# A change to a kernel

A Trainium2 kernel in raw Bass. Each change is traced through the code before it is run; then its result is given, and at the end why.

## The inputs

From the reference program:

~~~python
D_MODEL = 1024
BATCH = 1
SEQ = 256
DEPTH = 2
N_A = DEPTH // 2
N_B = DEPTH - N_A
N_META = 16
A_EXPAND = 128
A_HEADS = D_MODEL // A_EXPAND
A_DV = D_MODEL // A_HEADS
A_CHUNK = 64
B_HEADS = 16
B_HDIM = D_MODEL // B_HEADS
Q_BLOCK = 128
FG_BIAS_INIT = 2.0
D_FF = ((8 * D_MODEL // 3 + 63) // 64) * 64
CONV_W = 3
EPS = 1e-6
N_MIXERS = 2
N_GDN_LAYERS = (DEPTH + N_MIXERS - 1) // N_MIXERS
N_MLA_LAYERS = DEPTH // N_MIXERS
GDN_HEADS = 8
GDN_HEAD_DIM = 128
GDN_KEY_DIM = GDN_HEADS * GDN_HEAD_DIM
GDN_VALUE_DIM = GDN_HEADS * GDN_HEAD_DIM
GDN_CONV = 4
GDN_CHUNK = 64
GDN_IN = 2 * GDN_KEY_DIM + 2 * GDN_VALUE_DIM + 2 * GDN_HEADS
MLA_HEADS = 8
MLA_NOPE = 128
MLA_ROPE = 64
MLA_V = 128
MLA_Q_RANK = 384
MLA_KV_RANK = 256
MLA_IN = MLA_Q_RANK + MLA_KV_RANK + MLA_ROPE
ROPE_THETA = 10000.0
D_FF_2 = ((8 * D_MODEL + 3 * 256 - 1) // (3 * 256)) * 256
N_MOD = 6
_drawn_inputs = setup_inputs
def setup_inputs(seed=0):
    out = dict(first_inputs(seed))
    for name, value in second_inputs(seed + 1).items():
        if name != "x":
            out[name + "_2"] = value
    return out
def setup_inputs(seed=0):
    import zlib
    import numpy as np
    out = dict(_drawn_inputs(seed))
    spreads = {}
    factors = {'ada_b_2': 4.253,
     'norm_mix_g_2': 7.288,
     'norm_ffn_g_2': 5.751,
     'gdn_norm_g_2': 8.0,
     'mla_q_norm_g_2': 8.0,
     'mla_kv_norm_g_2': 8.0,
     'mla_w_uq_2': 2.704}
    for name, (base, spread) in spreads.items():
        noise = np.random.default_rng([zlib.crc32(name.encode()), seed]).standard_normal(out[name].shape)
        drawn = base * np.exp(spread * noise) if base else spread * noise
        out[name] = __import__('jax').numpy.asarray(drawn.astype(out[name].dtype))
    for name, factor in factors.items():
        out[name] = (out[name] * factor).astype(out[name].dtype)
    return out
~~~

## The kernel

This version passes the check below. Parts that the changes do not touch are left out, as marked.

~~~python
from contextlib import ExitStack
import concourse.bass as bass
from concourse import mybir
F32 = mybir.dt.float32
F32R = mybir.dt.float32r
ALU = mybir.AluOpType
ACT = mybir.ActivationFunctionType
AX = mybir.AxisListType
P = 128
D = 1024
KD = D // P
META = 16
SEQ = 256
T1 = META + SEQ
HEADS = 8
FOX_HEADS = 16
FF_TILES = 22
HALF_FF = FF_TILES // 2
CONV_LEAD = 2
EPS = 1e-6
# ... lines 21 to 62 left out
        self.sem = ctx.enter_context(nc.semaphore(name))
        self.base = 0
    def at(self, n):
        return self.base + n
    def passed(self, n):
        self.base += n
def fused_model(nc, w, params_d, consts_d, hT_d, c_d, pos_d, out_d):
    with ExitStack() as ctx:
# ... lines 71 to 85 left out
        bank = [ctx.enter_context(nc.psum_tensor(f"bank{i}", [P, 512], F32)) for i in range(8)]
        sigs = {}
        def sig(name):
            if name not in sigs:
                sigs[name] = Signal(ctx, nc, name)
            return sigs[name]
        def par(name, i=0, n=1, p0=0, p1=P):
            if isinstance(i, int):
                return params[p0:p1, PCOL[name] + i:PCOL[name] + i + n]
            return params[p0:p1, bass.ds(i + PCOL[name], n)]
        def con(name, c0=0, n=None, p0=0, p1=P):
            n = dict(CONSTS)[name] - c0 if n is None else n
            return consts[p0:p1, CCOL[name] + c0:CCOL[name] + c0 + n]
        ident, ones = con("ident"), con("ones")
# ... lines 100 to 104 left out
        starts, at = {}, 0
# ... lines 106 to 114 left out
        def each(eng, lo, hi, body, head=2):
# ... lines 116 to 170 left out
                step(r, r % SLOTS, r // SLOTS)
# ... lines 172 to 178 stand in the diff
                    if halves:
# ... lines 180 to 258 left out
                def tensor(pe):
                    def step(r, s, turn):
# ... lines 261 to 270 left out
                        for t in range(tiles):
                            o = where(r, s, t)[:, 0:width]
                            for k in range(k_tiles):
                                b = slice((t * k_tiles + k) * P, (t * k_tiles + k + 1) * P)
                                xk = k0 + k
                                begin = xk == 0
                                end = xk == (FF_TILES if halves else k_tiles) - 1
# ... lines 278 to 284 stand in the diff
                                                 stop=end)
# ... lines 286 to 368 left out
        def copy_out(name, tiles, dst, tile0, width, func=ACT.Copy, scale=1.0):
# ... lines 370 to 516 left out
                    def norm(k):
                        dve.wait_ge(ready.sem, ready.at(k + 1))
                        dve.wait_ge(gated.sem, gated.at(k + 1))
                        dve.scalar_tensor_tensor(work[:, k, 0:width], work[:, k, 0:width], gain(k), head_sq[:, k, :],
                                                 ALU.mult, ALU.mult).then_inc(normed.sem, 1)
# ... lines 522 to 704 left out
                def tile_taken(eng, event):
                    eng.wait_ge(copied_out.sem, copied_out.at(turn[event] + 1))
# ... lines 707 to 1018 left out
                closing[tile("gate", 0)] = starts["fox_gate"][0]
                opening = {tile(x, 2 * g): starts[f"fox_{x}{g}"][0] for x in "qkv" for g in range(4)}
                opening[tile("gate", 0)] = starts["fox_gate"][0]
# ... lines 1022 to 1040 left out
                def tile_taken(eng, event):
                    if event in split_at:
                        eng.wait_ge(made_low.sem, made_low.at(split_at[event] + 1))
                    else:
                        eng.wait_ge(copied_out.sem, copied_out.at(copies[event] + 1))
# ... lines 1046 to 1066 left out
                            if event == tile("gate", 0):
# ... lines 1068 to 1279 left out
                            tile_taken(act, tile("gate", 0))
# ... lines 1281 to 1294 left out
                    pool.tensor_tensor(pick[:, :], con("ident", 0, FOX_HEADS), con("ident", 32, FOX_HEADS),
                                       ALU.add).then_inc(mask_made.sem, 1)
# ... lines 1297 to 1337 left out
                self.passed = passed
# ... lines 1339 to 1344 stand in the diff
                T = g.rearrange("p h (x c) -> p (h x) c", x=2)
                room = lambda i, p0=0, p1=40: g[p0:p1, i, :]
                kbe, kdec = work[:, :, 0:P], work[:, :, P:2 * P]
                v1, S1 = kbe, kdec
                ring = [std[:, 0:SEQ], rstd[:, 0:SEQ]]
                rows = sbuf(scope, "gate_rows", [P, SEQ])
# ... lines 1351 to 1355 left out
                LoT = sbuf(scope, "lo_t", [P, 2, 4, C])
                late_q = sbuf(scope, "late_queries", [P, H, C])
                G, B, R, BR = 0, 32, 64, 96
                grown, beta, lean = (tok[:, :, i:i + H] for i in (G, B, R))
                half_done, tapped, conved, g_made = sig("gdn_half_done"), sig("tapped"), sig("conved"), sig("gates_made")
                silued, k_sq, ss_done = sig("silued"), sig("k_squared"), sig("k_sq_summed")
# ... lines 1362 to 1383 stand in the diff
                closes = lambda x, m: x == "ab" or m % 2 == 1
# ... lines 1385 to 1389 left out
                def at(pos, kind, *args):
                    plan.append((round(pos, 3), len(plan), kind, args))
# ... lines 1392 to 1396 left out
                        at(i + 0.65, "hi", item_of_tile(*t))
                    if closes(*t):
                        at(i + 0.7, "lo", item_of_tile(*t), 0)
                        at(i + 1.25, "lo", item_of_tile(*t), 1)
                at(0.6, "read", "ab", 0)
                at(0.75, "gates")
                for m in range(H):
# ... lines 1404 to 1416 stand in the diff
                    at(max(16.6 + 0.25 * h, 18.3 if h == H - 1 else 0), "silu", "q", h)
                    at(17.7 + 0.4 * h, "score", h)
                    at(17.85 + 0.4 * h, "attn", h)
                    taken = max(17.6 + h, 18.1 + 0.4 * h)
# ... lines 1421 to 1444 stand in the diff
                    slot_before |= {a: mine[i - 1] if i else None for i, a in enumerate(mine)}
# ... lines 1446 to 1450 left out
                def tile_taken(eng, x, m):
                    if x == "ab":
                        eng.wait_ge(d_step.sem, d_step.at(1))
                    elif x == "g":
                        eng.wait_ge(g_made.sem, g_made.at(m + 1))
                    else:
                        eng.wait_ge(conved.sem, conved.at(3 * conv_at[x, m] + 3))
                def left(t, s, side):
                    return t.rearrange("p u (b two s) -> p (u b) two s", two=2, s=s)[:, :, side, :]
# ... lines 1460 to 1466 left out
                def tensor(pe):
                    def product_half(x, m, half):
                        r, i = item_of_tile(x, m), turn[x, m]
                        s, t = r % SLOTS, m % 2
# ... lines 1471 to 1479 stand in the diff
                                pe.wait_ge(entry.split.sem, entry.split.at(k_ + 1))
                            pe.matmul(o, w_hi[:, s, w_], x_hi[:, k_, :], start=k_ == 0, stop=False)
# ... lines 1482 to 1497 left out
                    def spread_rows(h):
                        if h == 0:
# ... lines 1500 to 1519 stand in the diff
                            pe.wait_ge(lt_made.sem, lt_made.at(h))
# ... lines 1521 to 1530 left out
                    def level_a(u, l):
                        pe.wait_ge(lo_made.sem, lo_made.at(nth["mask", (u, l)] + 1))
# ... lines 1533 to 1540 stand in the diff
                        last.then_inc(a_done.sem, 1)
                    def level_b(u, l):
# ... lines 1543 to 1556 stand in the diff
                            pe.wait_ge(kt_out.sem, kt_out.at(3 * H))
                        else:
                            pe.wait_ge(vt_out.sem, vt_out.at(2 * m))
                        for x in range(2):
                            last = pe.transpose(bank[3][:, x * P:(x + 1) * P], v[:, m, x * C:(x + 1) * C], ident)
                        last.then_inc(v_turned.sem, 1)
# ... lines 1563 to 1570 stand in the diff
                            c = slice(x * C, (x + 1) * C)
# ... lines 1572 to 1578 stand in the diff
                            pe.matmul(bank[4 + u][:, a * SEQ:a * SEQ + P], TT[:, 2 * h, :], v[:, h, 0:C], start=True,
# ... lines 1580 to 1582 left out
                        last.then_inc(r1.sem, 1)
# ... lines 1584 to 1598 left out
                    def outputs(u):
# ... lines 1600 to 1605 left out
                        for a in range(2):
                            h = 2 * u + a
                            o = bank[2][:, a * SEQ:(a + 1) * SEQ]
                            pe.matmul(o[:, 0:C], LT[:, 2 * h, :], k[:, h, 0:C], start=True, stop=True)
                            pe.matmul(o[:, C:2 * C], S1[:, h, :], late_q[:, h, :], start=True, stop=False)
# ... lines 1611 to 1627 stand in the diff
                            steps_[kind](*args)
                def flat(t, u):
                    return t[:, 4 * u:4 * u + 4, :].rearrange("p n c -> p (n c)")
                def vector(dve):
                    def read(x, m):
# ... lines 1633 to 1643 stand in the diff
                                if tap == 2:
# ... lines 1645 to 1663 left out
                            dve.tensor_tensor_scan(rows[G:G + H, c], con("ones", p1=H), room(3, 0, H)[:, c], 0.0, ALU.mult,
                                                   ALU.add).then_inc(d_step.sem, 1)
# ... lines 1666 to 1670 left out
                    def take_tok():
                        dve.wait_ge(rows_turned.sem, rows_turned.at(1))
                        dve.tensor_copy(tok[:, :, :], bank[2][:, 0:2 * P].rearrange("p (x c) -> p x c",
                                                                                   x=2)).then_inc(tok_made.sem, 1)
                        dve.wait_ge(tok_made.sem, tok_made.at(1))
                        dve.tensor_tensor(lean[:, :, :], tok[:, :, R:R + H], tok[:, :, G:G + H],
                                          ALU.subtract).then_inc(tok_made.sem, 1)
                        dve.wait_ge(a_step.sem, a_step.at(8))
# ... lines 1679 to 1693 stand in the diff
                    def attn(h):
                        dve.wait_ge(aq_done.sem, aq_done.at(h + 1))
                        dve.wait_ge(kt_out.sem, kt_out.at(3 * h + 3))
                        dve.tensor_tensor(k[:, h, :], bank[2][:, 0:SEQ], v[:, h, :], ALU.mult).then_inc(attned.sem, 1)
                        dve.tensor_tensor(late_q[:, h, :], late_q[:, h, :], q[:, h, C:2 * C], ALU.mult).then_inc(q_dec.sem, 1)
# ... lines 1699 to 1709 stand in the diff
                            "p (a c) -> p a c", a=2)).then_inc(r2_out.sem, 1)
                    def recur3(u):
                        dve.wait_ge(r3.sem, r3.at(u + 1))
                        dve.tensor_copy(v1[:, 2 * u:2 * u + 2, :], bank[4 + u][:, SEQ:SEQ + 2 * P].rearrange(
# ... lines 1714 to 1728 stand in the diff
                        dve.wait_ge(hi_split.sem, r + 1)
                        if half:
                            dve.wait_ge(lo_half.sem, lo_half.at(r - LEAD - first + 1))
                        last = dve.tensor_tensor(w_lo[:, r % SLOTS, c], raw[:, r % SLOTS, c],
                                                 w_hi[:, r % SLOTS, c].bitcast(F32), ALU.subtract)
                        last.then_inc((lo_split if half else lo_half).sem, 1)
                    dve.memset(norm_eps[:, :], EPS * P * EPS)
# ... lines 1736 to 1742 stand in the diff
                lo_half = sig("lo_half_split")
                def scalar(act):
                    def read(x, m):
# ... lines 1746 to 1755 stand in the diff
                        column = ("qkv".index(x) * H + m) * 4 + 3
                        act.activation({"k": k, "q": q, "v": v}[x][:, m, :], o, ACT.Copy,
                                       scale=par("gdn_conv", column)).then_inc(tapped.sem, 1)
# ... lines 1759 to 1770 left out
                    def roots():
                        act.wait_ge(ss_done.sem, ss_done.at(H))
                        act.wait_ge(d_step.sem, d_step.at(7))
                        act.activation(room(4, B, B + H), bank[3][B:B + H, 0:SEQ], ACT.Ln,
                                       bias=eps_col[B:B + H, 0:1]).then_inc(a_step.sem, 1)
                        act.wait_ge(d_step.sem, d_step.at(9))
                        act.activation(rows[BR:BR + H, :], room(5, B, B + H), ACT.Exp).then_inc(a_step.sem, 1)
                    def take_tok():
                        act.wait_ge(tok_made.sem, tok_made.at(1))
                        act.activation(beta[:, :, :], tok[:, :, B:B + H], ACT.Exp).then_inc(a_step.sem, 1)
# ... lines 1781 to 1804 stand in the diff
                            wait_b(act, *slot_before[u, l])
                        act.activation(LoT[:, u // 2, :, :], bank[4 + u][:, :].rearrange("p (n c) -> p n c", n=4),
                                       ACT.Copy).then_inc(lot_out.sem, 1)
                    def turn_v(m):
# ... lines 1809 to 1818 left out
                    def square_q(u):
                        act.wait_ge(r3.sem, r3.at(u + 1))
                        act.activation(flat(TT, u).rearrange("p (a t) -> p a t", a=2), q[:, 2 * u:2 * u + 2, :], ACT.Square,
                                       scale=float(P * EPS ** 0.5)).then_inc(q_sq.sem, 1)
                    def outputs(u):
                        act.wait_ge(o_done.sem, o_done.at(u + 1))
# ... lines 1825 to 1847 stand in the diff
                    act.wait_ge(conved.sem, conved.at(3 * len(conv_at)))
                    act.wait_ge(g_made.sem, g_made.at(H))
                    act.sem_inc(item_out.sem, len(names))
                def gpsimd(pool):
                    def square(m):
# ... lines 1853 to 1856 left out
                    def first_level(u):
                        n = slice(4 * u, 4 * u + 4)
                        pool.wait_ge(lt_made.sem, lt_made.at(2 * u + 2))
                        pool.tensor_tensor(TT[:, n, :], LT[:, n, :], con("levels", 0, P).unsqueeze(1).broadcast_to([P, 4, P]),
                                           ALU.mult).then_inc(tt_first.sem, 1)
                        pool.wait_ge(tt_first.sem, tt_first.at(2 * u + 1))
                        pool.tensor_tensor(TT[:, n, :], ident.unsqueeze(1).broadcast_to([P, 4, P]), TT[:, n, :],
                                           ALU.subtract).then_inc(tt_first.sem, 1)
                    def mask(u, l):
                        if slot_before[u, l]:
                            wait_a(pool, *slot_before[u, l])
# ... lines 1868 to 1883 stand in the diff
                def passed():
                    entry.passed()
# ... lines 1886 to 1899 stand in the diff
# ... lines 1900 to 1914 left out
        with ExitStack() as outer:
# ... lines 1916 to 1929 stand in the diff
            k_nope = sbuf(outer, "k_nope", [P, 2 * HEADS, SEQ])
            q_mla = sbuf(outer, "q_mla", [P, HEADS + HEADS // 2, SEQ])
# ... lines 1932 to 2012 left out
def attention(nc, sbuf, sig, bank, name, n_heads, dv, chunks, logits, v_tok, out, con, ident, row_add=None):
# ... lines 2014 to 2019 left out
    pt_off, at = {}, 0
# ... lines 2021 to 2178 left out
    tiles = [(part, t) for part, n in parts for t in range(n)]
# ... lines 2180 to 2253 left out
    def put(name, v, at=0):
# ... lines 2255 to 2287 left out
    row, col = np.arange(P)[:, None], np.arange(P)[None, :]
# ... lines 2289 to 2293 left out
    levels = [(row // (2 * s) == col // (2 * s)) & (row % (2 * s) < s) & (col % (2 * s) >= s)
              for s in (1, 2, 4, 8, 16, 32, 64)]
# ... lines 2296 to 2320 left out
~~~

## The check

Each version is built for the chip and then run in the instruction-level simulator with its race detector on. The run must end, and the outputs must be finite and agree with the reference within bounds. A version can fail by a data race, a semaphore race, a deadlock, NaN or inf, wrong values, a read of memory that it has not written, or a refusal by the build. The simulator fills memory that was never written with NaN and refuses most reads of bytes that still belong to an earlier tile.

## Change 1, to the kernel above

~~~diff
--- before.py
+++ after.py
@@ -172,7 +172,7 @@
         class Product:
             def __init__(self, name, tiles, k_tiles, x_hi, x_lo, cols, act_out=None, dve_out=None, pool_out=None,
                          halves=False, signals=(), dve_late=None, act_late=None, entry=None, sums=None,
-                         sqrt_next=False, room=None, room_free=None, room_ready=None, squares=None, x_ready=None, x_step=1):
+                         sqrt_next=False, room=None, room_free=None, room_ready=None, squares=None, x_ready=None, x_step=1, x_pair=1):
                 first, n, blocks = starts[name]
                 width = cols[1] - cols[0]
                 def where(r, s, t):
@@ -278,7 +278,7 @@
                                 if entry and isinstance(r, int) and r == first and t == 0:
                                     pe.wait_ge(entry.split.sem, entry.split.at(k + 1))
                                 if x_ready and isinstance(r, int) and r <= first + 1:
-                                    pe.wait_ge(x_ready.sem, x_ready.at(x_step * (xk + 1)))
+                                    pe.wait_ge(x_ready.sem, x_ready.at(x_step * (xk // x_pair + 1)))
                                 pe.matmul(o, w_hi[:, s, b], x_hi[:, xk, cols[0]:cols[1]], start=begin, stop=False)
                                 pe.matmul(o, w_hi[:, s, b], x_lo[:, xk, cols[0]:cols[1]], start=False, stop=False)
                                 last = pe.matmul(o, w_lo[:, s, b], x_hi[:, xk, cols[0]:cols[1]], start=False,
@@ -1339,6 +1339,7 @@
         class Gdn:
             def __init__(self, scope, qkvg, both, entry, x_hi, x_lo):
                 H, C, groups, levels = HEADS, P, 4, 7
+                GATES_HELD = 4
                 q, k, v, g = (qkvg[:, i * H:(i + 1) * H, :] for i in range(4))
                 LT, TT = both[:, 0, :, :], both[:, 1, :, :]
                 decay = lambda h: v[:, h, :].rearrange("p (x c) -> p x c", x=2)
@@ -1362,22 +1363,24 @@
                 a_step, d_step, p_step = sig("gdn_act"), sig("gdn_dve"), sig("gdn_pool")
                 rows_turned, tok_made = sig("rows_turned"), sig("tok_made")
                 spread, kb_made, decayed = sig("spread"), sig("kb_made"), sig("pair_decayed")
-                br_spread = sig("beta_spread")
+                arg_made, k_turned = sig("decay_arg"), sig("k_turned")
                 kt_out, paired, lt_made = sig("k_taken"), sig("paired"), sig("lt_made")
                 tt_first, t_turned, t_first = sig("tt_first"), sig("t_turned"), sig("t_first")
                 lo_made, a_done, lot_out = sig("level_masked"), sig("lo_t_done"), sig("lo_t_out")
-                b_done, t_new, tt_new = sig("delta_done"), sig("t_updated"), sig("tt_updated")
+                b_done, t_new, tt_turned, tt_out = sig("delta_done"), sig("t_updated"), sig("tt_turned"), sig("tt_out")
                 v_turned, vt_out, aq_done, attned, q_dec = (sig("v_turned"), sig("v_taken"), sig("attn_paired"),
                                                             sig("attn_made"), sig("q_decayed"))
                 r1, r1_out, r2, r2_out, r3, r3_out = (sig(n) for n in ("u0_w1", "u0_w1_out", "state_done", "state_out",
                                                                        "v1_done", "v1_out"))
                 o_done, o_out, q_sq, o_summed = sig("o_done"), sig("o_out"), sig("q_squared"), sig("o_summed")
+                g_silued = sig("gates_silued")
                 logged, ready, gated, normed = sig("head_logged"), sig("head_rstd"), sig("head_gated"), sig("head_normed")
                 high, o_split = sig("gdn_x_high"), sig("gdn_x_split")
-                self.split = o_split
+                self.split, self.rooted = o_split, ready
                 names = ["gdn_ab"] + [f"gdn_{x}{m}" for x in "kqvg" for m in range(4)]
                 first = starts["gdn_ab"][0]
                 final = first + len(names) - 1
+                banks = lambda i: bank[(0, 1, 4, 5, 6, 7)[i % 6] if i <= H else i % 2]
                 tiles = [("ab", 0)] + [(x, m) for x in "kqvg" for m in range(H)]
                 turn = {t: i for i, t in enumerate(tiles)}
                 item_of_tile = lambda x, m: first if x == "ab" else starts[f"gdn_{x}{m // 2}"][0]
@@ -1404,13 +1407,13 @@
                     at(1.6 + m, "read", "k", m)
                     at(2.2 + m, "silu", "k", m)
                     at(2.25 + m, "square", m)
-                    at(2.8 + m, "sum_k", m)
+                    at(4.3 + 6 * m / 7, "sum_k", m)
                     at(9.6 + m, "read", "q", m)
                 at(9.85, "roots")
                 at(11.6, "turn_rows")
                 at(11.7, "tok")
                 for h in range(H):
-                    s = 12.1 + 0.5 * h
+                    s = 12.4 + 0.5 * h
                     at(s, "spread", h)
                     at(s + 1.0, "pair", h)
                     at(s + 1.1, "couple", h)
@@ -1421,24 +1424,36 @@
                     at(taken, "read", "v", h)
                     at(taken + 0.7, "silu", "v", h)
                     at(taken + 1.6, "turn_v", h)
-                    at(max(25.6 + h, 26.3 + h // 2), "read", "g", h)
+                    at(25.6 + h, "read", "g", h)
+                    at(max(30.8 + 0.25 * h, 25.8 + h), "gate", h)
                 for u in range(groups):
-                    at(13.8 + u, "first", u)
-                    at(15.1 + u, "turn_t", u)
+                    at(14.1 + u, "first", u)
+                    at(14.9 + u, "turn_t", u)
                     for l in range(1, levels):
-                        s = 16.1 + u + 2 * (l - 1)
-                        at(s - 0.95, "mask", u, l)
+                        s = 15.4 + u + 1.5 * (l - 1)
+                        at(s - 0.45, "mask", u, l)
                         at(s, "a", u, l)
                         at(s + 0.1, "lot", u, l)
-                        at(s + 1.0, "b", u, l)
-                        at(s + 1.1, "update", u, l)
-                    for n, kind in enumerate(("r1", "r2", "r3", "o", "sum", "norm", "split")):
-                        at(28.1 + u + n, kind, u)
+                        at(s + 0.5, "b", u, l)
+                        at(s + 0.6, "update", u, l)
+                        if l < levels - 1:
+                            at(s + 1.0, "turn_tt", u, l)
+                    s = 15.4 + u + 8.5
+                    for n, kind in enumerate(("r1", "r2", "r3", "o", "sum")):
+                        at(s + 0.5 * n, kind, u)
+                    at(s + 2.1, "root", u)
+                    at(29.2, "power", u)
+                    at(29.3, "norm", u)
+                    at(33.0 + 0.1 * u, "split", u)
+                at(29.4, "silu_g")
                 events = [(kind, args) for _, _, kind, args in sorted(plan)]
                 nth, seen = {}, {}
                 for kind, args in events:
                     nth[kind, args] = seen[kind] = seen.get(kind, -1) + 1
-                t_nth = {args: i for i, args in enumerate(a for kd, a in events if kd == "update" and a[1] < levels - 1)}
+                tile_before = {}
+                for i, t in enumerate(tiles):
+                    same = [e for e in tiles[:i] if banks(turn[e]) is banks(i)]
+                    tile_before[t] = same[-1] if same else None
                 slot_before = {}
                 for u in range(groups):
                     mine = [a for kd, a in events if kd == "a" and a[0] // 2 == u // 2]
@@ -1471,9 +1486,9 @@
                         if half == 0:
                             if opens(x, m):
                                 pe.wait_ge(lo_split.sem, r + 1)
-                            if i >= 2:
-                                tile_taken(pe, *tiles[i - 2])
-                        o = bank[i % 2][:, 0:SEQ]
+                            if tile_before[x, m]:
+                                tile_taken(pe, *tile_before[x, m])
+                        o = banks(i)[:, 0:SEQ]
                         for k_ in range(KD // 2 * half, KD // 2 * (half + 1)):
                             w_ = slice((t * KD + k_) * P, (t * KD + k_ + 1) * P)
                             if i == 0:
@@ -1500,20 +1515,15 @@
                             pe.wait_ge(tok_made.sem, tok_made.at(1))
                         else:
                             pe.wait_ge(kb_made.sem, kb_made.at(h))
-                            pe.wait_ge(decayed.sem, decayed.at(2 * h))
+                            pe.wait_ge(arg_made.sem, arg_made.at(2 * h))
                             pe.wait_ge(kt_out.sem, kt_out.at(3 * h))
-                        pe.matmul(bank[3][:, 0:SEQ], con("ident", BR + h, 1).broadcast_to([P, P]), rows[:, :],
-                                  start=True, stop=True)
-                        pe.matmul(bank[3][:, SEQ:SEQ + C], con("ident", G + h, 1).broadcast_to([P, P]), rows[:, C:2 * C],
-                                  start=True, stop=True).then_inc(br_spread.sem, 1)
+                        for n, row in enumerate((BR, G)):
+                            last = pe.matmul(bank[3][:, n * SEQ:(n + 1) * SEQ], con("ident", row + h, 1).broadcast_to([P, P]),
+                                             rows[:, :], start=True, stop=True)
+                        last.then_inc(spread.sem, 1)
                         for x in range(2):
-                            pe.transpose(bank[2][:, (2 + x) * P:(3 + x) * P], k[:, h, x * C:(x + 1) * C], ident)
-                        pe.matmul(bank[2][:, 0:SEQ], con("ident", G + h, 1).broadcast_to([P, P]), rows[:, :], start=True,
-                                  stop=False, skip_group_check=True)
-                        for x in range(2):
-                            last = pe.matmul(bank[2][:, x * C:(x + 1) * C], ident, con("causal_kq"), start=False, stop=True,
-                                             skip_group_check=True)
-                        last.then_inc(spread.sem, 1)
+                            last = pe.transpose(bank[2][:, x * P:(x + 1) * P], k[:, h, x * C:(x + 1) * C], ident)
+                        last.then_inc(k_turned.sem, 1)
                     def pair(h):
                         pe.wait_ge(kb_made.sem, kb_made.at(h + 1))
                         if h % 2:
@@ -1533,8 +1543,7 @@
                         if l == 1:
                             pe.wait_ge(t_first.sem, t_first.at(u + 1))
                         else:
-                            pe.wait_ge(t_new.sem, t_new.at(t_nth[u, l - 1] + 1))
-                            pe.wait_ge(tt_new.sem, tt_new.at(nth["update", (u, l - 1)] + 1))
+                            pe.wait_ge(tt_out.sem, tt_out.at(nth["turn_tt", (u, l - 1)] + 1))
                         for n in range(4):
                             last = pe.matmul(bank[4 + u][:, n * P:(n + 1) * P], Lo[:, u // 2, n, :], T[:, 4 * u + n, :],
                                              start=True, stop=True)
@@ -1543,14 +1552,18 @@
                         s = 1 << l
                         half = lambda t, side: t.rearrange("p (b two s) -> p b two s", two=2, s=s)[:, :, side, :]
                         pe.wait_ge(lot_out.sem, lot_out.at(nth["lot", (u, l)] + 1))
-                        if l < levels - 1:
-                            for n in range(4):
-                                pe.matmul(bank[4 + u][:, n * 64:(n + 1) * 64], TT[:, 4 * u + n, :],
-                                          half(LoT[:, u // 2, n, :], 0), start=True, stop=True)
                         for n in range(4):
-                            last = pe.matmul(bank[4 + u][:, SEQ + n * 64:SEQ + (n + 1) * 64], LoT[:, u // 2, n, :],
-                                             half(TT[:, 4 * u + n, :], 1), start=True, stop=True)
+                            if l < levels - 1:
+                                w_, x_ = TT[:, 4 * u + n, :], half(LoT[:, u // 2, n, :], 0)
+                            else:
+                                w_, x_ = LoT[:, u // 2, n, :], half(TT[:, 4 * u + n, :], 1)
+                            last = pe.matmul(bank[4 + u][:, n * 64:(n + 1) * 64], w_, x_, start=True, stop=True)
                         last.then_inc(b_done.sem, 1)
+                    def turn_tt(u, l):
+                        pe.wait_ge(t_new.sem, t_new.at(nth["update", (u, l)] + 1))
+                        for n in range(4):
+                            last = pe.transpose(bank[4 + u][:, n * P:(n + 1) * P], T[:, 4 * u + n, :], ident)
+                        last.then_inc(tt_turned.sem, 1)
                     def turn_v(m):
                         pe.wait_ge(silued.sem, silued.at(silu_at["v", m] + 1))
                         if m == 0:
@@ -1563,8 +1576,7 @@
                     def score(h):
                         pe.wait_ge(silued.sem, silued.at(silu_at["q", h] + 1))
                         if h == 0:
-                            pe.wait_ge(kb_made.sem, kb_made.at(H))
-                            pe.wait_ge(decayed.sem, decayed.at(2 * H))
+                            pe.wait_ge(kt_out.sem, kt_out.at(3 * H))
                         else:
                             pe.wait_ge(attned.sem, attned.at(h))
                         for x in range(2):
@@ -1572,7 +1584,7 @@
                             last = pe.matmul(bank[2][:, c], k[:, h, c], q[:, h, c], start=True, stop=True)
                         last.then_inc(aq_done.sem, 1)
                     def recur1(u):
-                        pe.wait_ge(tt_new.sem, tt_new.at(nth["update", (u, levels - 1)] + 1))
+                        pe.wait_ge(t_new.sem, t_new.at(nth["update", (u, levels - 1)] + 1))
                         pe.wait_ge(vt_out.sem, vt_out.at(4 * u + 4))
                         for a in range(2):
                             h = 2 * u + a
@@ -1611,17 +1623,13 @@
                             last = pe.matmul(o[:, C:2 * C], v1[:, h, :], k[:, h, C:2 * C], start=False, stop=True)
                         last.then_inc(o_done.sem, 1)
                     def sum_o(u):
+                        pe.wait_ge(q_sq.sem, q_sq.at(u + 1))
+                        pe.matmul(bank[4 + u][:, :], ones, flat(TT, u), start=True, stop=False)
                         pe.wait_ge(o_out.sem, o_out.at(2 * u + 2))
-                        pe.wait_ge(q_sq.sem, q_sq.at(u + 1))
-                        if u == 0:
-                            pe.wait_ge(vt_out.sem, vt_out.at(2 * H))
-                        else:
-                            pe.wait_ge(logged.sem, logged.at(u))
-                        pe.matmul(bank[3][:, :], ones, flat(LT, u), start=True, stop=False)
-                        pe.matmul(bank[3][:, :], ones, flat(TT, u), start=False, stop=True).then_inc(o_summed.sem, 1)
+                        pe.matmul(bank[4 + u][:, :], ones, flat(LT, u), start=False, stop=True).then_inc(o_summed.sem, 1)
                     entry.pe(pe)
                     steps_ = {"tile": product_half, "sum_k": sum_k, "turn_rows": turn_rows, "spread": spread_rows,
-                              "pair": pair, "turn_t": turn_t, "a": level_a, "b": level_b, "turn_v": turn_v, "score": score,
+                              "pair": pair, "turn_t": turn_t, "turn_tt": turn_tt, "a": level_a, "b": level_b, "turn_v": turn_v, "score": score,
                               "r1": recur1, "r2": recur2, "r3": recur3, "o": outputs, "sum": sum_o}
                     for kind, args in events:
                         if kind in steps_:
@@ -1633,11 +1641,11 @@
                         if x == "ab":
                             tile_ready(dve, x, m)
                             dve.wait_ge(p_step.sem, p_step.at(5))
-                            dve.tensor_scalar(room(0), bank[0][0:40, 0:SEQ], coef[0:40, 1:2], par("dt_bias", p1=40),
+                            dve.tensor_scalar(room(0), banks(0)[0:40, 0:SEQ], coef[0:40, 1:2], par("dt_bias", p1=40),
                                               ALU.mult, ALU.add).then_inc(d_step.sem, 1)
                         if x in "kqv":
                             n = conv_at[x, m]
-                            d, o = {"k": k, "q": q, "v": v}[x][:, m, :], bank[turn[x, m] % 2]
+                            d, o = {"k": k, "q": q, "v": v}[x][:, m, :], banks(turn[x, m])
                             column = ("qkv".index(x) * H + m) * 4
                             for tap in (2, 1, 0):
                                 back = 3 - tap
@@ -1679,15 +1687,20 @@
                         dve.tensor_tensor(grown[:, :, :], grown[:, :, :], tok[:, :, BR:BR + H],
                                           ALU.mult).then_inc(tok_made.sem, 1)
                     def spread_rows(h):
-                        dve.wait_ge(br_spread.sem, br_spread.at(h + 1))
+                        dve.wait_ge(spread.sem, spread.at(h + 1))
                         if h >= 2:
                             dve.wait_ge(paired.sem, paired.at(h - 1))
                         else:
                             dve.wait_ge(ss_done.sem, ss_done.at(H))
                         dve.tensor_tensor(ring[h % 2], k[:, h, :], bank[3][:, 0:SEQ], ALU.mult).then_inc(kb_made.sem, 1)
+                        for x in range(2):
+                            c = slice(x * C, (x + 1) * C)
+                            dve.scalar_tensor_tensor(v[:, h, c], bank[3][:, SEQ + x * C:SEQ + (x + 1) * C],
+                                                     lean[:, x, h:h + 1], con("causal_kq"), ALU.add,
+                                                     ALU.add).then_inc(arg_made.sem, 1)
                     def couple(h):
                         dve.wait_ge(paired.sem, paired.at(h + 1))
-                        dve.wait_ge(decayed.sem, decayed.at(2 * h + 2))
+                        dve.wait_ge(decayed.sem, decayed.at(h + 1))
                         o = bank[4 + h // 2][:, (h % 2) * SEQ:(h % 2 + 1) * SEQ]
                         dve.tensor_tensor(LT[:, 2 * h:2 * h + 2, :], o.rearrange("p (x c) -> p x c", x=2), decay(h),
                                           ALU.mult).then_inc(lt_made.sem, 1)
@@ -1699,11 +1712,10 @@
                     def update(u, l):
                         s = 1 << l
                         dve.wait_ge(b_done.sem, b_done.at(nth["b", (u, l)] + 1))
-                        o = bank[4 + u][:, :].rearrange("p (a b s) -> p a b s", a=2, s=s)
-                        for side, t, done in ((0, T, t_new), (1, TT, tt_new)):
-                            if side or l < levels - 1:
-                                d = left(t[:, 4 * u:4 * u + 4, :], s, side)
-                                dve.tensor_tensor(d, d, o[:, side, :, :], ALU.subtract).then_inc(done.sem, 1)
+                        o = bank[4 + u][:, 0:SEQ].rearrange("p (b s) -> p b s", s=s)
+                        side = int(l == levels - 1)
+                        d = left((TT if side else T)[:, 4 * u:4 * u + 4, :], s, side)
+                        dve.tensor_tensor(d, d, o, ALU.subtract).then_inc(t_new.sem, 1)
                     def recur2(u):
                         dve.wait_ge(r2.sem, r2.at(u + 1))
                         dve.tensor_copy(S1[:, 2 * u:2 * u + 2, :], bank[4 + u][:, 0:2 * P].rearrange(
@@ -1714,15 +1726,21 @@
                             "p (a c) -> p a c", a=2)).then_inc(r3_out.sem, 1)
                     def norm(u):
                         dve.wait_ge(ready.sem, ready.at(u + 1))
-                        dve.wait_ge(gated.sem, gated.at(u + 1))
                         y = k[:, 2 * u:2 * u + 2, :]
                         dve.scalar_tensor_tensor(y, y, par("gdn_norm"), flat(TT, u).rearrange("p (a t) -> p a t", a=2),
                                                  ALU.mult, ALU.mult).then_inc(normed.sem, 1)
+                    def gate(h):
+                        dve.wait_ge(normed.sem, normed.at(h // 2 + 1))
+                        if h < GATES_HELD:
+                            dve.wait_ge(g_silued.sem, g_silued.at(1))
+                        else:
+                            dve.wait_ge(g_made.sem, g_made.at(h + 1))
+                        dve.tensor_tensor(k[:, h, :], k[:, h, :], g[:, h, :], ALU.mult).then_inc(gated.sem, 1)
                     def split_x(u):
+                        n = slice(2 * u, 2 * u + 2)
                         dve.wait_ge(high.sem, high.at(u + 1))
-                        for a in range(2):
-                            dve.tensor_tensor(x_lo[:, 2 * u + a, :], k[:, 2 * u + a, :], x_hi[:, 2 * u + a, :].bitcast(F32),
-                                              ALU.subtract).then_inc(o_split.sem, 1)
+                        dve.tensor_tensor(x_lo[:, n, :], k[:, n, :], x_hi[:, n, :].bitcast(F32),
+                                          ALU.subtract).then_inc(o_split.sem, 1)
                     def low_part(r, half):
                         r, n = r + LEAD, item_of(r + LEAD)[3] * P // 2
                         c = slice(half * n, (half + 1) * n)
@@ -1736,7 +1754,7 @@
                     entry.dve(dve)
                     steps_ = {"read": read, "gates": gates, "roots": roots, "tok": take_tok, "spread": spread_rows,
                               "couple": couple, "attn": attn, "update": update, "r2": recur2, "r3": recur3, "norm": norm,
-                              "split": split_x, "lo": low_part}
+                              "gate": gate, "split": split_x, "lo": low_part}
                     for kind, args in events:
                         if kind in steps_:
                             steps_[kind](*args)
@@ -1746,10 +1764,10 @@
                         if x == "ab":
                             return
                         tile_ready(act, x, m)
-                        o = bank[turn[x, m] % 2][:, 0:SEQ]
+                        o = banks(turn[x, m])[:, 0:SEQ]
                         if x == "g":
                             wait_a(act, m // 2, levels - 1)
-                            act.activation(g[:, m, :], o, ACT.Silu).then_inc(g_made.sem, 1)
+                            act.activation(g[:, m, :], o, ACT.Copy if m < GATES_HELD else ACT.Silu).then_inc(g_made.sem, 1)
                             return
                         if x == "v":
                             act.wait_ge(attned.sem, attned.at(m + 1))
@@ -1781,24 +1799,25 @@
                         act.wait_ge(tok_made.sem, tok_made.at(2))
                         act.activation(grown[:, :, :], tok[:, :, G:G + H], ACT.Exp).then_inc(a_step.sem, 1)
                     def spread_rows(h):
-                        act.wait_ge(spread.sem, spread.at(h + 1))
+                        act.wait_ge(k_turned.sem, k_turned.at(h + 1))
                         if h == 0:
                             act.wait_ge(tok_made.sem, tok_made.at(3))
-                        for x in range(2):
-                            act.activation(v[:, h, x * C:(x + 1) * C], bank[2][:, x * C:(x + 1) * C], ACT.Exp,
-                                           bias=lean[:, x, h:h + 1]).then_inc(decayed.sem, 1)
-                        act.wait_ge(br_spread.sem, br_spread.at(h + 1))
-                        act.wait_ge(kb_made.sem, kb_made.at(h + 1))
-                        act.activation(late_q[:, h, :], bank[3][:, SEQ:SEQ + C], ACT.Exp).then_inc(kt_out.sem, 1)
-                        act.activation(kbe[:, h, :], bank[2][:, 3 * P:4 * P], ACT.Copy,
+                        act.activation(kbe[:, h, :], bank[2][:, P:2 * P], ACT.Copy,
                                        scale=grown[:, 1, h:h + 1]).then_inc(kt_out.sem, 1)
-                        act.wait_ge(decayed.sem, decayed.at(2 * h + 1))
-                        act.activation(kdec[:, h, :], bank[2][:, 2 * P:3 * P], ACT.Copy,
+                        act.wait_ge(arg_made.sem, arg_made.at(2 * h + 2))
+                        act.activation(v[:, h, :], v[:, h, :], ACT.Exp).then_inc(decayed.sem, 1)
+                        act.activation(late_q[:, h, :], bank[3][:, SEQ + C:2 * SEQ], ACT.Exp).then_inc(kt_out.sem, 1)
+                        act.wait_ge(decayed.sem, decayed.at(h + 1))
+                        act.activation(kdec[:, h, :], bank[2][:, 0:P], ACT.Copy,
                                        scale=v[:, h, C - 1:C]).then_inc(kt_out.sem, 1)
                     def turn_t(u):
                         act.wait_ge(t_turned.sem, t_turned.at(u + 1))
                         act.activation(T[:, 4 * u:4 * u + 4, :], bank[4 + u][:, :].rearrange("p (n c) -> p n c", n=4),
                                        ACT.Copy).then_inc(t_first.sem, 1)
+                    def turn_tt(u, l):
+                        act.wait_ge(tt_turned.sem, tt_turned.at(nth["turn_tt", (u, l)] + 1))
+                        act.activation(TT[:, 4 * u:4 * u + 4, :], bank[4 + u][:, :].rearrange("p (n c) -> p n c", n=4),
+                                       ACT.Copy).then_inc(tt_out.sem, 1)
                     def level_out(u, l):
                         wait_a(act, u, l)
                         if slot_before[u, l]:
@@ -1825,23 +1844,30 @@
                         o = bank[2][:, :].rearrange("p (a t) -> p a t", a=2)
                         act.activation(flat(LT, u).rearrange("p (a t) -> p a t", a=2), o, ACT.Square).then_inc(o_out.sem, 1)
                         act.activation(k[:, 2 * u:2 * u + 2, :], o, ACT.Copy).then_inc(o_out.sem, 1)
-                    def norm(u):
+                    def root(u):
                         act.wait_ge(o_summed.sem, o_summed.at(u + 1))
-                        act.activation(flat(TT, u), bank[3][:, :], ACT.Ln, scale=1.0 / P,
+                        act.activation(flat(TT, u), bank[4 + u][:, :], ACT.Ln, scale=1.0 / P,
                                        bias=norm_eps[:, 0:1]).then_inc(logged.sem, 1)
+                    def power(u):
                         act.wait_ge(logged.sem, logged.at(u + 1))
                         act.activation(flat(TT, u), flat(TT, u), ACT.Exp, scale=-0.5).then_inc(ready.sem, 1)
+                    def silu_g():
+                        act.wait_ge(g_made.sem, g_made.at(GATES_HELD))
+                        d = g[:, 0:GATES_HELD, :]
+                        act.activation(d, d, ACT.Silu).then_inc(g_silued.sem, 1)
                     def split_x(u):
-                        act.wait_ge(normed.sem, normed.at(u + 1))
+                        n = slice(2 * u, 2 * u + 2)
+                        act.wait_ge(gated.sem, gated.at(2 * u + 2))
                         act.wait_ge(item_done.sem, final + 1)
-                        act.activation(x_hi[:, 2 * u:2 * u + 2, :], k[:, 2 * u:2 * u + 2, :], ACT.Copy).then_inc(high.sem, 1)
+                        act.activation(x_hi[:, n, :], k[:, n, :], ACT.Copy).then_inc(high.sem, 1)
                     def high_part(r):
                         r = r + LEAD
                         split_hi(act, r, r % SLOTS, r // SLOTS, item_of(r)[3])
                     entry.act(act)
                     steps_ = {"read": read, "gates": gates, "silu": silu, "roots": roots, "tok": take_tok,
-                              "spread": spread_rows, "turn_t": turn_t, "lot": level_out, "turn_v": turn_v, "r1": recur1,
-                              "r3": square_q, "o": outputs, "norm": norm, "split": split_x, "hi": high_part}
+                              "spread": spread_rows, "turn_t": turn_t, "turn_tt": turn_tt, "lot": level_out, "turn_v": turn_v, "r1": recur1,
+                              "r3": square_q, "o": outputs, "root": root, "power": power,
+                              "silu_g": silu_g, "split": split_x, "hi": high_part}
                     for kind, args in events:
                         if kind in steps_:
                             steps_[kind](*args)
@@ -1868,16 +1894,11 @@
                         pool.tensor_tensor(Lo[:, u // 2, :, :], LT[:, 4 * u:4 * u + 4, :],
                                            con("levels", l * P, P).unsqueeze(1).broadcast_to([P, 4, P]),
                                            ALU.mult).then_inc(lo_made.sem, 1)
-                    def norm(u):
-                        pool.wait_ge(o_out.sem, o_out.at(2 * u + 2))
-                        pool.wait_ge(g_made.sem, g_made.at(2 * u + 2))
-                        n = slice(2 * u, 2 * u + 2)
-                        pool.tensor_tensor(k[:, n, :], k[:, n, :], g[:, n, :], ALU.mult).then_inc(gated.sem, 1)
                     for n, (d, value) in enumerate(((rows[:, :], 0.0), (coef[:, 1:2], 1.0), (one_col[:, :], 0.0),
                                                     (one_col[:, 39:40], 1.0), (coef[32:64, 1:2], -1.0))):
                         pool.memset(d, value).then_inc(p_step.sem, 1)
                         pool.wait_ge(p_step.sem, p_step.at(n + 1))
-                    steps_ = {"square": square, "first": first_level, "mask": mask, "norm": norm}
+                    steps_ = {"square": square, "first": first_level, "mask": mask}
                     for kind, args in events:
                         if kind in steps_:
                             steps_[kind](*args)
@@ -1886,14 +1907,14 @@
                     n_b = groups * (levels - 1)
                     for s_, n_ in ((half_done, 2 * H), (tapped, 3 * H), (conved, 9 * H), (g_made, H), (silued, 3 * H),
                                    (k_sq, H), (ss_done, H), (a_step, 8), (d_step, 9), (p_step, 5), (rows_turned, 1),
-                                   (tok_made, 3), (spread, H), (br_spread, H), (kb_made, H), (decayed, 2 * H),
+                                   (tok_made, 3), (spread, H), (arg_made, 2 * H), (k_turned, H), (kb_made, H), (decayed, H),
                                    (kt_out, 3 * H), (paired, H), (lt_made, H), (tt_first, 2 * groups), (t_turned, groups),
                                    (t_first, groups), (lo_made, n_b), (a_done, n_b), (lot_out, n_b), (b_done, n_b),
-                                   (t_new, n_b - groups), (tt_new, n_b), (v_turned, H), (vt_out, 2 * H), (aq_done, H),
+                                   (t_new, n_b), (tt_turned, n_b - groups), (tt_out, n_b - groups), (v_turned, H), (vt_out, 2 * H), (aq_done, H),
                                    (attned, H), (q_dec, H), (r1, groups), (r1_out, 2 * groups), (r2, groups),
                                    (r2_out, groups), (r3, groups), (r3_out, groups), (o_done, groups), (o_out, 2 * groups),
-                                   (q_sq, groups), (o_summed, groups), (logged, groups), (ready, groups), (gated, groups),
-                                   (normed, groups), (high, groups), (o_split, H), (lo_half, len(names))):
+                                   (q_sq, groups), (o_summed, groups), (logged, groups), (ready, groups), (gated, H), (g_silued, 1),
+                                   (normed, groups), (high, groups), (o_split, groups), (lo_half, len(names))):
                         s_.passed(n_)
                 self.sync, self.scalar, self.vector, self.gpsimd, self.tensor = sync, scalar, vector, gpsimd, tensor
                 self.passed = passed
@@ -1916,14 +1937,14 @@
             qkvg = sbuf(outer, "qkvg", [P, 4 * HEADS, SEQ])
             pair_room = sbuf(outer, "coupling_inverse", [P, 4 * D])
             both = pair_room[:, :].rearrange("p (a n c) -> p a n c", a=2, c=P)
-            room = pair_room[:, :].rearrange("p (s t d) -> p s t d", s=2, t=2)
+            room = qkvg[:, :, :].rearrange("p (s two t n) c -> p s two t (n c)", s=2, two=2, t=2)[:, :, 0, :, :]
             x_hi, x_lo = sbuf(outer, "x_hi_e", [P, KD, SEQ], F32R), sbuf(outer, "x_lo_e", [P, KD, SEQ], F32R)
             entry = NormEntry(lambda k: h[:, k, META:T1], KD, real, modcol(0, 1), x_hi, x_lo, x_at=0,
                               shift=modcol(0, 0), residual=(gain1(1, 3), True))
             gdn = Gdn(outer, qkvg, both, entry, x_hi, x_lo)
             run(gdn, Product("gdn_out", 2, KD, x_hi, x_lo, (0, SEQ),
                              act_out=copy_out("gdn_out", 2, work[:, :, META:T1], 0, SEQ), sqrt_next=True, room=room,
-                             room_free=starts["gdn_out"][0], room_ready=(gdn.split, HEADS), x_ready=gdn.split))
+                             room_free=starts["gdn_out"][0], room_ready=(gdn.rooted, HEADS // 2), x_ready=gdn.split, x_pair=2))
         ffn_layer(0, real, modcol(0, 4), "gu0", "dn0", (modcol(0, 2), False), 0, shift=modcol(0, 3))
         modulation_scales(1, [(1, "norm_mix")])
         with ExitStack() as outer:
~~~

### Trace

1. Hunks in order.
 - `Product` gains `x_pair`; its wait becomes `x_step * (xk // x_pair + 1)`.
 - `GATES_HELD = 4`. New semaphores `arg_made, k_turned, tt_turned, tt_out, g_silued`; `br_spread, tt_new` go. `banks(i)` picks the tile bank.
 - Schedule: `sum_k` later, levels 1.5 apart, new `turn_tt, root, power, silu_g, gate`. `tile_before` replaces `tiles[i - 2]`.
 - `spread_rows`: BR and G fill bank 3, k transposes fill bank 2[0:256]; the decay argument is built on DVE into `v`, and Exp runs in place.
 - `level_b`/`update`: T only for l<6, TT only for l=6; `turn_tt` rebuilds TT through bank 4+u.
 - `sum_o` moves to bank 4+u. Gating moves from Pool to DVE. `o_split` counts 4, `room` moves into qkvg.

2. Tile banks. The formula gives ab→0, k0..k7→1,4,5,6,7,0,1,4, and from i=9 on i%2: q0→1, q1→0. `same[-1]` gives k5→ab (`d_step` 1), k6→k0, k7→k1, q0→k6 and q1→k5, each met by `conved.at(3*conv_at+3)`. Could k7 in bank 4 meet `pair(0)`? `pair` waits `kb_made.at(h + 1)`, a DVE increment behind k7's conv and `ss_done.at(H)`. That orders it. Earlier phases' users of banks 4 to 7 are in left-out lines; tile 0 waits `entry.split` for each k, which puts the entry's work before the new banks.

3. `sum_k`. m=7 sits at 4.3+6=10.3, after `roots` at 9.85. ACT and DVE stop in `roots` until PE reaches 10.3. Can PE be held there by them? q1 (i=10) needs k5 conved (read at 6.6), and is the second tile of its item, so no `lo_split` wait. `square(7)` is at 9.25, and its silu at 9.2 is ahead of `roots` on ACT. If squares share two ring slots, `square(m+2)` would wait for `sum_k(m)`, which precedes `sum_k(m+2)` on PE. No cycle appears.

4. `spread_rows`, h=0: PE waits `tok_made` 1, so bank 2 has been read by `take_tok`, and bank 3's Ln precedes the rows being turned. It writes bank 3[0:256] (BR), [256:512] (G), increments `spread`, then transposes into bank 2 and increments `k_turned`. DVE reads bank 3 for `kb_made`, then twice for `arg_made`. ACT reads bank 2[128:256] for kbe, then waits `arg_made` 2h+2 before Exp and before reading bank 3[384:512]. ACT and DVE therefore do not meet in bank 3. PE at h=3 waits `kb_made` 3, `arg_made` 6, `kt_out` 9, every reader of h=2. h=7 ends at `kt_out` 24, which `score(0)` waits for.

5. Is the new DVE operand legal and written? `scalar_tensor_tensor` has one PSUM input, the `lean` [P,1] scalar and `causal_kq` in SBUF. A DVE read after a DVE write needs a wait or an explicit drain: ACT waits `tok_made.at(2)` before the grown Exp, and DVE waits `a_step.at(8)` after it, which is that Exp by count. The value is G + lean + causal, the old sum before Exp. G columns C:2C are now at 384, and `late_q` reads 128 columns there. Transposed block x=1 is at P:2P and x=0 at 0:P, matching kbe and kdec. kdec's scale is covered by `decayed.at(h + 1)`.

6. Who else relied on two `decayed` increments? `couple` waits h+1; `attn` waits `kt_out` 3h+3, behind Exp. `passed` has H. That count agrees.

7. Tied events: `pair(h-2)` is at s+1.0 = 12.4+0.5h, equal to `spread(h)`. DVE's spread waits `paired.at(h - 1)`. `pair(h-2)` was inserted earlier, so `len(plan)` puts it first on PE. No deadlock comes from the tie.

8. Level l=1, u=0: mask 14.95, a 15.4, lot 15.5, b 15.9, update 16.0, turn 16.4, next a 16.9. `level_b` overwrites bank 4+u after `lot_out`. Four 64-column results fill 0:256; `update` views them as 256/s by s, the shape of `left(T[4u:4u+4], s, 0)`. `turn_tt` waits `t_new`, ACT copies all 512 columns, and the next a waits `tt_out`. For l=6 b uses LoT and TT half 1, and update changes TT side 1: the old second branch. TT is T's transpose, so rebuilding it preserves the old side-1 result.

9. Slots: with u=0,1 the a order is 15.4, 16.4, 16.9, 17.9. Mask(0,2) at 16.45 needs a(1,1) at 16.4; lot(0,2) at 17.0 needs b(1,1) at 16.9. Both come earlier. u=3 at l=6: a 25.9, update 26.5, r1 26.9; `turn_v(7)` is at 26.2, so `vt_out` 16 is reachable. `t_new` totals n_b and `tt_out` n_b−groups, as passed.

10. g overlays T. Reading g0 at 25.6 waits `wait_a(0, 6)`; a(0,6) at 22.9 is T's last read, since b at l=6 does not use T and `turn_tt` stops at l=5. That overlay stays safe.

11. `sum_o(u)` writes bank 4+u with start=True on TT, then adds LT. Its waits are `q_sq` and `o_out`. Has DVE's `recur3` read that bank? `outputs(u)`, earlier on PE, multiplies by `v1`; its wait lines are left out, but its ACT consumers and order are unchanged. ACT's Ln waits `o_summed`, so overwriting TT is ordered. The removed `vt_out`/`logged` waits protected bank 3, no longer used here.

12. Gating. `silu_g` at 29.4 follows copies 0 to 3 (28.6). Gates fall at 30.8 … 32.3, 32.8; g7 is read at 32.6. `gate` waits `normed`, then `g_silued` or `g_made.at(h + 1)`. ACT's split waits `gated` 2u+2 and `item_done` before touching x_hi. Norm before gate gives the same product.

13. Room: 32 rows = 2·2·2·4. With two=0 it covers rows 0-7 (q) and 16-23 (v), shape [P,2,2,1024] as before; k and g are untouched. `ready` at 4 follows `o_summed` 4, hence all PE reads of v and q, and `square_q`; attn's q read precedes `late_q`'s use in `outputs`. Norm's later TT read is no longer in the room. The last `x_ready` is 7//2+1 = 4, equal to `o_split`'s total.

14. Net three semaphores more; the full count is not printed. No fault was found. The riskiest new access is weights written over q and v while norms still run, closed by `room_ready=(gdn.rooted, HEADS // 2)`. The forecast is a pass, with residual doubt in the left-out waits and in the first use of banks 4 to 7.

Verdict before the run: it passes the check (chance of passing: 83 in 100).

### Result

The version passed the check. It also gave the right result on a Trainium2 chip.

## Why change 1 passed

A near version deadlocked:

~~~text
DeadlockException: Deadlock detected!
simulate(): machine quiescent with 15 timeline(s) still parked — deadlock:
  Core 0: PE waits for ACT, ACT waits for PE.
  The program has branches, so an instruction said to be still to come may never run.
  Core 0: PE is stuck at I-11790 (EventSemaphore, just before kernel.py:1631): v_taken (Sem217) is 14 and mus
~~~

From that version to this one:

~~~diff
--- before.py
+++ after.py
@@ -1624,12 +1624,8 @@
                         last.then_inc(o_done.sem, 1)
                     def sum_o(u):
-                        if u == 0:
-                            pe.wait_ge(vt_out.sem, vt_out.at(2 * H))
-                        else:
-                            pe.wait_ge(logged.sem, logged.at(u))
                         pe.wait_ge(q_sq.sem, q_sq.at(u + 1))
-                        pe.matmul(bank[3][:, :], ones, flat(TT, u), start=True, stop=False)
+                        pe.matmul(bank[4 + u][:, :], ones, flat(TT, u), start=True, stop=False)
                         pe.wait_ge(o_out.sem, o_out.at(2 * u + 2))
-                        pe.matmul(bank[3][:, :], ones, flat(LT, u), start=False, stop=True).then_inc(o_summed.sem, 1)
+                        pe.matmul(bank[4 + u][:, :], ones, flat(LT, u), start=False, stop=True).then_inc(o_summed.sem, 1)
                     entry.pe(pe)
                     steps_ = {"tile": product_half, "sum_k": sum_k, "turn_rows": turn_rows, "spread": spread_rows,
@@ -1851,5 +1847,5 @@
                     def root(u):
                         act.wait_ge(o_summed.sem, o_summed.at(u + 1))
-                        act.activation(flat(TT, u), bank[3][:, :], ACT.Ln, scale=1.0 / P,
+                        act.activation(flat(TT, u), bank[4 + u][:, :], ACT.Ln, scale=1.0 / P,
                                        bias=norm_eps[:, 0:1]).then_inc(logged.sem, 1)
                     def power(u):
~~~

The riskiest place is `sum_o`, which now runs before the last V transpose. By the plan `sum_o(0)` falls at 23.9 + 2.0 = 25.9, while `turn_v(7)` falls at 24.6 + 1.6 = 26.2. PE issues in plan order.

The near version still summed in `bank[3]`, which `turn_v` also uses, so it kept `pe.wait_ge(vt_out.sem, vt_out.at(2 * H))` for u = 0. That wait needs 16, but the transpose leading to the last two counts stands behind it on PE. The message fits: `v_taken` is 14 = 2 × 7, so V tiles 0 to 6 were taken. ACT's `square_q(1)` at 25.9 waits for `r3` and is likely where ACT was parked, though the message does not name its instruction.

The old plan had `sum` for u = 0 at 32.1, after 26.2, so the same wait could be met there.

The passing version writes `bank[4 + u]`, reads it in `root`, and needs neither the `vt_out` nor the `logged` wait. `root` waits for `o_summed`. Before the first sum matmul stands the `q_sq` wait; that `recur3` has left the bank depends on the wait lines of `outputs`, not printed. The rule comes from the code: a wait may not need work placed later on its own queue.

The trace in hindsight. The forecast was right. Step 11 decided it: `sum_o` moved to bank 4+u and the removed waits had guarded bank 3. It did not compare `sum_o(0)` at 25.9 with `turn_v(7)` at 26.2, so it missed that keeping the `vt_out` wait would hang. Step 9 had the 26.2, but used it only for `r1` of u = 3.



Step 11's order after `recur3` rested on left-out wait lines, and the `o_out` wait comes only after the first matmul into the bank. Step 2 (earlier users of banks 4 to 7) and step 3 (two ring slots for the squares) also rested on left-out lines. The pass settles these doubts for the simulated run, and the semaphore count was accepted by the build. The chip run gave the right result.

To carry over. When a schedule change moves a step earlier on an in-order queue, compare the plan position of each wait it keeps with the position of the work that meets it, above all a wait that only guards a shared PSUM bank. If the step moves to another bank, check that the reader moves too and that earlier readers of the new bank are waited for.
